# A change to a kernel

A Trainium2 kernel in raw Bass. Each change is traced through the code before it is run; then its result is given, and at the end why.

## The inputs

From the reference program:

~~~python
D_MODEL = 1024
BATCH = 1
SEQ = 256
DEPTH = 2
NORM_EPS = 1e-6
GLA_HEADS = 4
GLA_DV = D_MODEL // 8
GLA_DK = GLA_DV // 2
GLA_LOWRANK = 16
GLA_TAU = 16.0
GLA_CHUNK = 64
NSA_HEADS = 8
NSA_KV_GROUPS = 2
NSA_HEAD_DIM = D_MODEL // 16
CMP_BLOCK = 32
CMP_STRIDE = 16
CMP_HIDDEN = 4 * NSA_HEAD_DIM
SEL_BLOCK = 64
N_SELECT = 8
WINDOW = 512
Q_BLOCK = 128
D_INNER = 2 * D_MODEL
SSM_HEAD_DIM = 64
SSM_HEADS = D_INNER // SSM_HEAD_DIM
SSM_GROUPS = 4
SSM_STATE = 128
CONV_K = 4
SSM_CHUNK = 64
CONV_CH = D_INNER + 2 * SSM_GROUPS * SSM_STATE
FFN_DENSE = ((8 * D_MODEL // 3 + 127) // 128) * 128
N_EXPERTS = 8
TOP_K = 2
FFN_EXPERT = 7 * D_MODEL // 2
N_EVEN = (DEPTH + 1) // 2
N_ODD = DEPTH // 2
HYB_SPLITS = (GLA_HEADS * GLA_DK, GLA_HEADS * GLA_DK, GLA_HEADS * GLA_DV, GLA_LOWRANK, GLA_HEADS * GLA_DV,
              NSA_HEADS * NSA_HEAD_DIM, 6 * NSA_KV_GROUPS * NSA_HEAD_DIM, 3 * NSA_HEADS)
HYB_IN = sum(HYB_SPLITS)
SSM_SPLITS = (D_INNER, CONV_CH, SSM_HEADS)
def setup_inputs(seed=0):
    out = dict(first_inputs(seed))
    for name, value in second_inputs(seed + 1).items():
        if name != "x":
            out[name + "_2"] = value
    return out
def setup_inputs(seed=0):
    import zlib
    import numpy as np
    out = dict(_drawn_inputs(seed))
    spreads = {}
    factors = {'gla_gk_bias': 5.545,
     'nsa_cmp_pe': 5.256,
     'dense_mod_b': 2.887,
     'ssm_conv_b': 4.995,
     'ssm_d': 3.194,
     'moe_mod_b': 2.681,
     'gdn_norm_g_2': 8.0,
     'ffn_conv_b_2': 8.0}
    for name, (base, spread) in spreads.items():
        noise = np.random.default_rng([zlib.crc32(name.encode()), seed]).standard_normal(out[name].shape)
        drawn = base * np.exp(spread * noise) if base else spread * noise
        out[name] = __import__('jax').numpy.asarray(drawn.astype(out[name].dtype))
    for name, factor in factors.items():
        out[name] = (out[name] * factor).astype(out[name].dtype)
    return out
~~~

## The kernel

This version passes the check below. Parts that the changes do not touch are left out, as marked.

~~~python
import numpy as np
import concourse.bass as bass
from concourse import mybir
from concourse.alu_op_type import AluOpType as ALU
from contextlib import ExitStack, contextmanager
F32 = mybir.dt.float32
R32 = mybir.dt.float32r
AF = mybir.ActivationFunctionType
AX = mybir.AxisListType
D = 1024
T = 256
KC = 8
# ... lines 13 to 21 left out
NE = 8
BIG = 1e30
CAP = 128
NOWHERE = (NE + 2) * CAP
def constants():
# ... lines 27 to 65 left out
    c["place"] = np.concatenate([np.tile(np.arange(NE) * CAP, (128, 2)), NOWHERE + p[:, None] + np.array([[0, 128]]), p[:, None] % 32 == np.arange(NE)[None, :]], 1)
# ... lines 67 to 73 left out
class Signal:
    def __init__(self, book, sem, name, by=1):
        self.book, self.sem, self.name, self.by, self.n = book, sem, name, by, 0
    def up(self, event=None):
        self.n += self.by
        if event is not None:
# ... lines 80 to 83 left out
    def at(self, event):
        if self.book.counting:
            return self.sem, self.book.value.get((self.name, event), 1)
        return self.sem, self.book.value[self.name, event]
# ... lines 88 to 94 left out
class Engine:
    def __init__(self, e):
        self.e, self.passed = e, {}
    def wait_ge(self, sem, n):
        if n > self.passed.get(sem, 0):
            self.passed[sem] = n
            if self.e:
                self.e.wait_ge(sem, n)
# ... lines 103 to 113 left out
    def tensor_scalar(self, o, a, s1, op0, s2=None, op1=None):
        if not self.e:
            return DONE
        return self.e.tensor_scalar(o, a, s1, None, op0) if op1 is None else self.e.tensor_scalar(o, a, s1, s2, op0, op1)
# ... lines 118 to 161 left out
class Ring:
# ... lines 163 to 168 left out
    def take(self, key, i=None):
        if i is None:
            i, self.next = self.next, (self.next + 1) % len(self.tensors)
        was = self.book.left.get((self.name, self.now[i]), NOTHING)
        assert self.book.counting or self.now[i] is None or was is not NOTHING, (self.now[i], key)
# ... lines 174 to 211 left out
    def __init__(self, key, of, ks, cs, last, home=None, apart=0):
        self.apart = apart
        self.key, self.of, self.ks, self.cs, self.last, self.home = key, of, ks, cs, last, home
# ... lines 215 to 237 left out
class Units:
    def __init__(self, S, name, units, size, stack=None, slots=None, buffers=None, depth=NUNIT):
        c = S.c
        self.depth = depth
        self.on_gpsimd = ()
        self.S, self.name, self.units = S, name, list(units)
        self.slots = slots or c.slots
        if buffers:
            self.hi, self.lo = buffers
            return
        self.hi = c.sb(f"uh_{S.name}_{name}", [128, depth, size], stack, R32)
        self.lo = c.sb(f"ul_{S.name}_{name}", [128, depth, size], stack, R32)
# ... lines 250 to 263 left out
        u, S = self.units[n], self.S
# ... lines 265 to 269 left out
    def low_signal(self, n):
        return self.S.g if n in self.on_gpsimd else self.S.v
    def split_lo(self, e, n):
        u, S = self.units[n], self.S
        s = self.place(u)
        e.wait_ge(*S.a.at((self.name, "hi", n)))
        e.tensor_tensor(self.view(self.lo, n), u.raw(s.t), self.view(self.hi, n).bitcast(F32), ALU.subtract).then_inc(*self.low_signal(n).up((self.name, "lo", n)))
        if u.last and not u.home:
            self.slots.leave(u.key, self.low_signal(n))
    def parts(self, e, n):
        e.wait_ge(*self.low_signal(n).at((self.name, "lo", n)))
        return self.whole(self.hi, n), self.whole(self.lo, n)
    def used(self, n):
        self.S.t.mark((self.name, "used", n))
    def columns(self, e, n, hT, hTl, o, c0=0, w=128, ready=None, idle=0):
        hi, lo = self.parts(e, n)
        idle_products(self.S.c, e, o[:, 0:128], idle)
        for k in range(KC):
            if ready:
                e.wait_ge(*ready(k))
            x, y = hi[:, k, c0:c0 + w], lo[:, k, c0:c0 + w]
# ... lines 291 to 294 left out
    def rows(self, e, n, hT, hTl, o, h):
        hi, lo = self.parts(e, n)
        ks = self.units[n].ks
        hs = slice(h * 128, (h + 1) * 128)
        for i, k in enumerate(range(ks.start, ks.stop)):
            e.matmul(o, hT[:, k, hs], hi[:, i, :], k == 0, False)
            e.matmul(o, hTl[:, k, hs], hi[:, i, :], False, False)
            m = e.matmul(o, hT[:, k, hs], lo[:, i, :], False, k == KC - 1)
# ... lines 303 to 321 left out
class Kit:
# ... lines 323 to 331 left out
        slots = self.sb("slots", [128, NSLOT, SLOT])
        self.slot = [slots[:, i, :] for i in range(NSLOT)]
        self.slots = self.ring("slots", self.slot, "weights")
# ... lines 335 to 338 left out
    def sb(self, name, shape, stack=None, dt=F32):
        return (self.ctx if stack is None else stack).enter_context(self.nc.sbuf_tensor(name, list(shape), dt))
# ... lines 341 to 346 left out
    def put(self, at, name, shape, dt=F32):
# ... lines 348 to 373 left out
    def load(self, e, key, src, of, pieces=None, slots=None):
# ... lines 375 to 380 left out
    def columns(self, e, key, w, c0, n, slots=None):
        self.load(e, key, w[:, c0:c0 + n].rearrange("(k p) n -> p k n", p=128), (KC, n), slots=slots)
    def whole(self, e, key, w, slots=None):
# ... lines 384 to 386 left out
    def rows(self, e, key, w, r0, n, slots=None):
# ... lines 388 to 404 left out
def turn_tensor(c, e, S, src, ready, idle=(0, 0)):
# ... lines 406 to 440 left out
def modulated_scalar(c, e, S, name, hT, h, own_first=False):
# ... lines 442 to 472 left out
def project_tensor(c, e, S, U, hi, lo, first, tiles, ready, banks=None, begin=None, after=None):
    count = len(tiles)
    o = {}
    def one(n, h):
        u_hi, u_lo = U.parts(e, first + n)
        hs = slice(h * 128, (h + 1) * 128)
        for f, g in enumerate(tiles[n]):
# ... lines 480 to 490 left out
            for i in range(2):
                cs = slice(i * 512, (i + 1) * 512)
                m = e.matmul(o[h, i].t[:, :], lo[:, g, hs], u_hi[:, f, cs], False, end)
# ... lines 494 to 518 left out
def project_quarters(c, e, S, U, hi, lo, first, tiles, ready, banks=None, begin=None, after=None, hold=2):
    count = len(tiles)
    o = {}
    def one(n, h, i):
        u_hi, u_lo = U.parts(e, first + n)
        hs, cs = slice(h * 128, (h + 1) * 128), slice(i * 512, (i + 1) * 512)
        for f, g in enumerate(tiles[n]):
# ... lines 526 to 531 left out
            m = e.matmul(o[h, i].t[:, :], lo[:, g, hs], u_hi[:, f, cs], False, end)
# ... lines 533 to 580 left out
def first(c):
    io, K, X, xn = c.io, c.K, c.X, c.xn
    S = c.first = Stage(c, "first")
# ... lines 584 to 606 left out
        at = 0
# ... lines 608 to 631 left out
    W = io["hyb_mod_w"][0]
    src = lambda part, k, n: W[part, k * 128:(k + n) * 128, :].rearrange("(a p) n -> p a n", p=128)
# ... lines 634 to 645 left out
        at = 0
# ... lines 647 to 733 left out
        for name, slot, third, which in SIDE:
# ... lines 735 to 812 left out
    S.sync, S.tensor, S.vector, S.scalar, S.gpsimd = sync, tensor, vector, scalar, gpsimd
    return S
def hybrid(c):
    io, K, X, xn, vec, ones = c.io, c.K, c.X, c.xn, c.vec, c.ones
    F = c.first
    S = c.hyb = Stage(c, "hyb")
    v, a, t, g = S.v, S.a, S.t, S.g
    W = io["hyb_w_in"][0]
# ... lines 821 to 865 left out
    U = Units(S, "in", units, 1024, pg)
# ... lines 867 to 879 left out
    O = Units(S, "out", tile_units(("hyb_out", 0), 4, 1) + tile_units(("hyb_out", 4), 4, 1), 1024, buffers=[U.lo, c.put(45, "ul_hyb_out", [128, 3, 1024], R32)])
# ... lines 881 to 883 left out
    NU = len(U)
    LR, R, QK, V, Q, C, KV0, GT, KV1 = 0, 1, 5, 9, 13, 17, 19, 21, 22
    def heads(dst):
        for gi in range(2):
            for k in range(KC):
                yield (dst[:, k, :].rearrange("p (r g d) -> p g r d", g=2, d=64)[:, gi, :, :],
                       W[k * 128:(k + 1) * 128, 1552 + gi * 256:1552 + (gi + 1) * 256].rearrange("p (r d) -> p r d", d=64))
    def sync(e):
        c.columns(e, "hyb_r", W, 1024, 528)
        c.columns(e, "hyb_qk", W, 0, 512)
        c.columns(e, "hyb_v", W, 512, 512)
        c.load(e, "hyb_q", None, (KC, 512), heads)
        c.columns(e, "hyb_c", W, 2064, 256)
        c.columns(e, "hyb_kv", W, 2320, 256)
        c.columns(e, "hyb_kw", W, 2576, 280)
# ... lines 899 to 1516 left out
    def attention_vector(e):
# ... lines 1518 to 1538 left out
        O.split_lo(e, 0)
# ... lines 1540 to 1543 left out
        O.split_lo(e, 1)
# ... lines 1545 to 1568 left out
    def tensor(e):
        c.side_banks = bs
        for n in range(NU + AHEAD):
# ... lines 1572 to 1578 left out
        project_quarters(c, e, S, O, mh, ml, 0, [[k] for k in range(8)], lambda k: v.at(("ml", k)), [[5, 6], [7, 2]], None, out_after)
# ... lines 1580 to 1582 left out
    def scalar(e):
# ... lines 1584 to 1588 left out
        for n in range(AHEAD, NU + AHEAD):
            if n < NU:
# ... lines 1591 to 1594 left out
        e.wait_ge(*t.at(("in", "used", NU - 1)))
# ... lines 1596 to 1604 left out
    def vector(e):
# ... lines 1606 to 1608 left out
        U.split_lo(e, 0)
        modulated_low(c, e, S, hT, hTl, 1)
        U.split_lo(e, 1)
        for n in range(AHEAD, NU + AHEAD):
            if n < NU:
                U.split_lo(e, n)
# ... lines 1615 to 1622 left out
        O.split_lo(e, 2)
# ... lines 1624 to 1630 left out
        O.split_lo(e, 3)
        c.side_v.step()
        O.split_lo(e, 4)
        c.side_v.step()
        mix_vector(e, range(4, 8))
        for n in range(5, 8):
            c.side_v.step()
            O.split_lo(e, n)
# ... lines 1639 to 1645 left out
    S.sync, S.tensor, S.vector, S.scalar, S.gpsimd = sync, tensor, vector, scalar, gpsimd
# ... lines 1647 to 1668 left out
def dense(c):
    io, X, xn = c.io, c.X, c.xn
    before = c.hyb
    S = c.dense = Stage(c, "dense")
# ... lines 1673 to 1677 left out
    NU = len(units)
    U = Units(S, "w", units + down_units("dense", 22), 2048, buffers=[c.put(at, f"u{n}_dense_w", [128, 3, 2048], R32) for n, at in (("h", 86.5), ("l", 110.5))])
    EARLY = 3
# ... lines 1681 to 1687 left out
    def tensor(e):
# ... lines 1689 to 1691 left out
        for n in range(NU):
# ... lines 1693 to 1698 left out
        project_tensor(c, e, S, U, hTh, hTl, NU, [[2 * k, 2 * k + 1] for k in range(11)], lambda k: v.at(("hTl", k)))
# ... lines 1700 to 1707 left out
    def scalar(e):
        e.wait_ge(*before.v.at("attention_end"))
        for n in range(EARLY):
# ... lines 1711 to 1715 left out
        for n in range(AHEAD, len(U) + AHEAD):
            if EARLY <= n < len(U):
                U.split_hi(e, n)
            m = n - AHEAD
            if 0 <= m < NU and m % 2:
# ... lines 1721 to 1732 left out
            if m == NU:
                split_h_scalar(e, 21)
        S.a.mark("end")
    def early_vector(e):
        U.split_lo(e, 0)
    def vector(e):
# ... lines 1739 to 1745 left out
        for n in range(1, EARLY):
            U.split_lo(e, n)
        c.side_v.pace = (6, 7)
        for n in range(AHEAD, len(U) + AHEAD):
            if EARLY <= n < len(U):
                U.split_lo(e, n)
            m = n - AHEAD
            if 0 <= m < NU:
# ... lines 1754 to 1765 left out
            elif m >= NU:
                if m == NU:
# ... lines 1768 to 1775 left out
    S.early_vector, S.units, S.down = early_vector, U, NU
    S.sync, S.tensor, S.vector, S.scalar, S.gpsimd = sync, tensor, vector, scalar, gpsimd
    return S
def mamba(c):
    io, K, X, xn, vec, ones, gates = c.io, c.K, c.X, c.xn, c.vec, c.ones, c.gates
    before = c.dense
    S = c.mamba = Stage(c, "ssm")
    v, a, t, g = S.v, S.a, S.t, S.g
    W = io["ssm_w_in"][0]
    DEEP = 4
    LEAD = DEEP - 1
    EARLY = 2
# ... lines 1788 to 1826 left out
    U = Units(S, "w", units + [u for r in range(0, 16, 4) for u in tile_units(("ssm", "down", r), 4, 1)], 1024, depth=DEEP,
              buffers=[c.put(at, f"u{n}_ssm_w", [128, DEEP, 1024], R32) for n, at in (("h", 86.5), ("l", 110.5))])
# ... lines 1829 to 1851 left out
    c.made = c.nc.dram_tensor("moe_made", (NE * CAP, D), F32).ap()
# ... lines 1853 to 1855 left out
    def sync(e):
        c.columns(e, "ssm_dt", W, 5120, 32)
        for i in (4, 5, 0):
            c.columns(e, ("ssm_x", i), W, 2048 + i * 512, 512)
        for i in range(4):
            if i < 3:
                c.columns(e, ("ssm_x", i + 1), W, 2048 + (i + 1) * 512, 512)
            c.columns(e, ("ssm_z", i), W, i * 512, 512)
# ... lines 1864 to 1867 left out
    def gpsimd(e):
# ... lines 1869 to 1880 left out
        for x in range(1, NE):
            e.dma_start(c.sent[x * CAP:(x + 1) * CAP, :].rearrange("p (a n) -> p a n", n=256), bc(zero[:, :], 1, 4)).then_inc(*c.zeroed.up("zeroed"))
        e.dma_start(c.made[(NE - 1) * CAP:NE * CAP, :].rearrange("p (a n) -> p a n", n=256), bc(zero[:, :], 1, 4)).then_inc(*c.zeroed.up("zeroed"))
# ... lines 1884 to 2093 left out
        project_tensor(c, e, S, U, yh, yl, OUT, [[k] for k in range(16)], lambda k: v.at(("yl", k // 4)), [[0, 1], [2, 3]],
                       None, lambda e, n: parts(part_tensor, e, OUT + n))
        S.t.mark("end")
    def scalar(e):
        e.wait_ge(*before.t.at(("w", "used", len(before.units) - 3)))
        for n in range(EARLY):
# ... lines 2100 to 2104 left out
        for n in range(EARLY, LEAD):
# ... lines 2106 to 2113 left out
    def early_vector(e):
        for n in range(EARLY):
            U.split_lo(e, n)
    def vector(e):
        c.side_v.pace = (1, 1)
        c.side_v.until(("moe", "rows"))
        c.lead("side_end")
        enter(e)
        modulated_vector(c, e, S, "ssm", hT, hTl, 0)
        norm_vector(c, e, S, 1)
        modulated_vector(c, e, S, "ssm", hT, hTl, 1)
        modulated_low(c, e, S, hT, hTl, 0)
        modulated_low(c, e, S, hT, hTl, 1)
        for n in range(EARLY, LEAD):
            U.split_lo(e, n)
        e.wait_ge(*landed.at("consts"))
        for i in range(2):
            e.tensor_copy(dD[i * 64:(i + 1) * 64, :], drow[i * 64:(i + 1) * 64, :].rearrange("p (i two) -> p two i", two=2)[:, i, :]).then_inc(*v.up("dD"))
        for n in range(max(len(U), LAST)):
            if n + LEAD < len(U):
                U.split_lo(e, n + LEAD)
            if n < OUT:
                tile_vector(e, n)
            parts(part_vector, e, n)
        S.v.mark("end")
        c.moe.early_vector(e)
        gated_vector(c, e, S, U, "ssm", c.moe)
    S.early_vector, S.units = early_vector, U
    S.sync, S.tensor, S.vector, S.scalar, S.gpsimd = sync, tensor, vector, scalar, gpsimd
    return S
def experts(c):
    io, K, X, xn, ones, gates = c.io, c.K, c.X, c.xn, c.ones, c.gates
    before = c.mamba
    M = c.moe = Stage(c, "moe")
    again = c.again = Stage(c, "again")
    HT = c.put(98.5, "HT3", [128, KC, T])
    ph = c.above(114.5)
    PT = [c.sb(f"PTe{i}", [128, 2, 128], ph, R32) for i in range(2)]
    rw = c.sb("rw", [128, KC, 32], ph)
    L, gt = c.sb("L", [128, 2, NE], ph), c.sb("egate", [128, 2, NE], ph)
    sel, pos = c.sb("esel", [128, 2, NE], ph), c.sb("epos", [128, 2, NE], ph)
    pr = c.sb("pr", [128, 2, 2, 64], ph)
    e1_ = c.sb("e1_", [128, 2], ph)
    fl, fli = c.sb("fl", [1, 2], ph), c.sb("fli", [1, 1], ph, mybir.dt.int32)
    place = c.sb("place", [128, 18 + NE], ph)
    rank, one, sec, row, over = [c.sb(n, [128, 2, NE], ph) for n in ("erank", "eone", "esec", "erow", "eover")]
    pick, share = c.sb("epick", [128, 4, NE], ph), c.sb("eshare", [128, 4], ph)
    rowf, rowm = c.sb("erowf", [128, 4], ph), c.sb("erowm", [128, 4], ph)
    to, fro = c.sb("eto", [128, 4], ph, mybir.dt.int32), c.sb("efro", [128, 4], ph, mybir.dt.int32)
    ph.close()
    raw = c.put(40.5, "first", [128, KC, 512])
    hTh, hTl = c.put(40.5, "ehTh", [128, 28, 128], R32), c.put(54.5, "ehTl", [128, 28, 128], R32)
    XGh, XGl = c.put(106.5, "XGh", [128, KC, 128], R32), c.put(110.5, "XGl", [128, KC, 128], R32)
    XGf, Y = HT[:, 0:4, :].rearrange("p a (b s) -> p (a b) s", s=128), HT[:, 4:8, :].rearrange("p a b -> p (a b)")
    Yh, Yl = c.put(120, "eYh", [128, D], R32), c.put(102.5, "eYl", [128, D], R32)
    Pe = c.put(68.5, "Pe", [128, 2, 128])
    Lg = c.put(69.5, "Lg", [128, 2, 128])
    Xrow, Yrow = c.put(120, "Xrow", [128, D]), [HT[:, 0:4, :].rearrange("p a b -> p (a b)"), c.put(120, "Yrow1", [128, D]), c.put(102.5, "Yrow2", [128, D])]
    place_landed, sent_landed = c.event_signal("place_landed", 16), c.event_signal("moe_sent_landed", 16)
    xrow_landed, made_landed = c.event_signal("moe_xrow_landed", 16), c.event_signal("moe_made_landed", 16)
    yrow_landed = [c.event_signal(f"moe_yrow{i}_landed", 16) for i in range(3)]
    hrow = [c.put(70.5 + 2 * i, f"hrow{i}", [128, 512]) for i in range(2)]
    router_landed, norm_landed, raw_landed = c.event_signal("router_landed", 16), c.event_signal("final_norm_landed", 16), c.event_signal("raw_landed", 16)
    fn = gates[1]
    s1, s2 = c.s12["moe"]
    g = gates[GATE_SLOT["moe"]]
    RAW = ("moe", 0, 1, 1)
    raw_place = lambda: Place(None, raw[:, :, :].rearrange("p a b -> p (a b)"), NOTHING, None, raw_landed.at("raw"))
    def units_of(rest):
        out = []
        for x in range(NE):
            for j in range(7):
                for p_ in range(2):
                    for k0 in (0, 4):
                        key = ("moe", x, j, p_)
                        out.append(Unit(key, (KC, 512), slice(k0, k0 + 4), slice(0, 512), k0 > 0, raw_place if key == RAW and not rest else None))
            out += down_units(("moe", x), 28)
        return out
    U = Units(M, "w", units_of(False), 2048, buffers=[c.put(at, f"u{n}_moe_w", [128, 3, 2048], R32) for n, at in (("h", 16.5), ("l", 74.5))])
    EARLY = 1
# ... lines 2194 to 2199 stand in the diff
    def pieces(e, rest, slots):
        for x in range(NE):
            Wg, Wd = io["moe_w_gu"][0][x], io["moe_w_down"][0][x]
            for j in range(7):
                for p_ in range(2):
                    key = ("moe", x, j, p_)
                    if key == RAW and not rest:
                        before.wait_for(e, "end")
                        e.dma_start(raw[:, :, :].rearrange("p k n -> p (k n)"), Wg[7 * p_ + j]).then_inc(*raw_landed.up("raw"))
                    else:
                        c.whole(e, key, Wg[7 * p_ + j], slots)
            for r in range(0, 28, 4):
                c.whole(e, (("moe", x), "down", r), Wd[r // 4], slots)
    def placed(S, x):
        return S is again or x in (0, NE - 1)
    def gather_tensor(e, S, blk, x, step):
        if step == 1 and (S is again or x == NE - 1):
            ps = ubanks.take((S.name, "PT", x))
            e.wait_ge(*ps.was)
            e.wait_ge(*S.v.at(("Pe", x)))
            for hf in range(2):
                m = e.transpose(ps.t[:, hf * 128:(hf + 1) * 128], Pe[:, hf, :], K["ident"])
            m.then_inc(*S.t.up(("PT", x)))
        if step in (2, 3):
            k0 = 4 * (step - 2)
            ps = ubanks.take((S.name, "XG", x, k0))
            e.wait_ge(*ps.was)
            if S is M and x:
                e.wait_ge(*xrow_landed.at(("xrow", x)))
                for k in range(k0, k0 + 4):
                    m = e.transpose(ps.t[:, (k - k0) * 128:(k - k0 + 1) * 128], Xrow[:, k * 128:(k + 1) * 128], K["ident"])
                m.then_inc(*S.t.up(("XG", x, k0)))
                return
            if S is M and k0 == 0:
                idle_products(c, e, ps.t[:, 0:128], 3)
            e.wait_ge(*S.v.at(("Pe", x)))
            for k in range(k0, k0 + 4):
                for hf in range(2):
                    m = e.matmul(ps.t[:, (k - k0) * 128:(k - k0 + 1) * 128], xn[:, hf, k * 128:(k + 1) * 128], Pe[:, hf, :], hf == 0, hf == 1)
            m.then_inc(*S.t.up(("XG", x, k0)))
    def gather_vector(e, S, blk, x, step):
        if step == 0 and placed(S, x):
            e.wait_ge(*M.v.at("pos"))
            if x:
                e.wait_ge(*S.t.at(("XG", x - 1, 4)))
            for hf in range(2):
                e.tensor_scalar(Pe[:, hf, :], K["iota"][:, blk * CAP:blk * CAP + 128], pos[:, hf, x:x + 1], ALU.is_equal, sel[:, hf, x:x + 1], ALU.mult).then_inc(*S.v.up(("Pe", x)))
        if step == 2 and (S is again or x == NE - 1):
            ps = c.psum.of((S.name, "PT", x))
            e.wait_ge(*S.t.at(("PT", x)))
            if x > 1 and S is again:
                e.wait_ge(*S.t.at(("put", x - 2)))
            e.tensor_copy(PT[x % 2][:, :, :].rearrange("p h t -> p (h t)"), ps.t[:, 0:256]).then_inc(*S.v.up(("PT", x)))
            c.psum.leave((S.name, "PT", x), S.v)
        if step in (3, 4):
            k0 = 4 * (step - 3)
            ps = c.psum.of((S.name, "XG", x, k0))
            e.wait_ge(*S.t.at(("XG", x, k0)))
            if x:
                e.wait_ge(*S.v.at(("XGl", x - 1, 4)))
            else:
                e.wait_ge(*M.t.at("logits"))
            for k in range(k0, k0 + 4):
                e.tensor_scalar(XGf[:, k, :], ps.t[:, (k - k0) * 128:(k - k0 + 1) * 128], s1[:, k:k + 1], ALU.mult, s2[:, k:k + 1], ALU.add).then_inc(*S.v.up(("XGf", x, k0)))
            c.psum.leave((S.name, "XG", x, k0), S.v)
        if step == 5:
            for k0 in (0, 4):
                low_rows_vector(e, S, x, k0)
    def low_rows_vector(e, S, x, k0):
        e.wait_ge(*S.a.at(("XGh", x, k0)))
        e.tensor_tensor(XGl[:, k0:k0 + 4, :], XGf[:, k0:k0 + 4, :], XGh[:, k0:k0 + 4, :].bitcast(F32), ALU.subtract).then_inc(*S.v.up(("XGl", x, k0)))
    def gather_scalar(e, S, blk, x, step):
        if step == 5:
            if x:
                e.wait_ge(*S.t.at(("row", x - 1, 6, 1)))
            for k0 in (0, 4):
                e.wait_ge(*S.v.at(("XGf", x, k0)))
                e.activation(XGh[:, k0:k0 + 4, :], XGf[:, k0:k0 + 4, :], AF.Copy).then_inc(*S.a.up(("XGh", x, k0)))
    def hidden_tensor(e, S, x, j):
        ps = ubanks.take((S.name, "hT", x, j))
# ... lines 2280 to 2284 left out
    def hidden_scalar(e, S, x, j):
# ... lines 2286 to 2289 left out
        elif S is M:
            e.wait_ge(*S.v.at(("w", "lo", 7)))
# ... lines 2292 to 2309 left out
    def put_vector(e, S, x):
        e.wait_ge(*M.v.at("gate"))
        for hf in range(2):
# ... lines 2313 to 2320 left out
            if x == NE - 1:
                S.v.mark(("X_half", hf))
    def use_tensor(e, S, W, n):
        x, l = at(n)
        hi, lo = W.parts(e, n)
        if l < 28:
# ... lines 2327 to 2331 left out
            for i in range(4):
                k = k0 + i
                e.matmul(ps.t[:, :], XGh[:, k, :], hi[:, i, :], k == 0, False)
                e.matmul(ps.t[:, :], XGh[:, k, :], lo[:, i, :], False, False)
                m = e.matmul(ps.t[:, :], XGl[:, k, :], hi[:, i, :], False, k == KC - 1)
            m.then_inc(*S.t.up(("row", x, j, p_)))
            W.used(n)
            if p_ == 0 and k0 and j:
                hidden_tensor(e, S, x, j - 1)
            if l == 7 and x and S is again:
# ... lines 2342 to 2344 left out
        for f in range(2):
            r = 2 * d + f
            e.wait_ge(*S.v.at(("hTl", x, r // 4)))
            for i in range(2):
# ... lines 2349 to 2352 left out
                e.matmul(ps.t[:, :], hTh[:, r, :], lo[:, f, cs], False, False)
# ... lines 2354 to 2359 left out
        W.used(n)
        if d == 0:
            hidden_tensor(e, S, x, 6)
    def use_scalar(e, S, n):
        x, l = at(n)
        if l == 2 and x and S is again:
# ... lines 2366 to 2377 left out
                e.activation(hrow[j % 2][:, :], ps.t[:, :], AF.Silu).then_inc(*S.a.up(("silu", x, j)))
                c.psum.leave((S.name, "row", x, j, 0), S.a)
        elif l == 28:
            hidden_scalar(e, S, x, 6)
    def rounded_sum_scalar(e, S, x):
        for i in range(2):
            cs = slice(i * 512, (i + 1) * 512)
            e.wait_ge(*S.v.at(("Y", x, i)))
            e.activation(Yh[:, cs], Y[:, cs], AF.Copy).then_inc(*S.a.up(("Yh", x, i)))
    def low_sum_vector(e, S, x):
        for i in range(2):
            cs = slice(i * 512, (i + 1) * 512)
            e.wait_ge(*S.a.at(("Yh", x, i)))
            e.tensor_tensor(Yl[:, cs], Y[:, cs], Yh[:, cs].bitcast(F32), ALU.subtract).then_inc(*S.v.up(("Yl", x, i)))
    def use_vector(e, S, n):
        x, l = at(n)
        if l == 4 and x and S is again:
            low_sum_vector(e, S, x - 1)
        if l < 28:
            j = l // 4
            if l % 4 == 1 and j:
                hidden_vector(e, S, x, j - 1)
            if l % 4 == 3:
                ps = c.psum.of((S.name, "row", x, j, 1))
                e.wait_ge(*S.t.at(("row", x, j, 1)))
                e.wait_ge(*S.a.at(("silu", x, j)))
                e.tensor_tensor(hrow[j % 2][:, :], hrow[j % 2][:, :], ps.t[:, :], ALU.mult).then_inc(*S.v.up(("h", x, j)))
                c.psum.leave((S.name, "row", x, j, 1), S.v)
            if l == 7 and x and S is again:
                put_vector(e, S, x - 1)
            if S is M and x == NE - 1 and l in COMING_BACK:
                come_back_vector(e, COMING_BACK.index(l))
            return
        if l == 28:
            hidden_vector(e, S, x, 6)
        if l == PER - 1 and (x < NE - 1 or S is again):
            summed_vector(e, S, x)
    COMING_BACK = (12, 14, 16, 18)
    def come_back_vector(e, i):
        o = X[:, i % 2, :]
        e.wait_ge(*M.v.at("share"))
        e.wait_ge(*yrow_landed[i % 3].at(("yrow", i)))
        if i > 1:
            e.wait_ge(*M.v.at(("back", i - 2)))
        e.scalar_tensor_tensor(o, Yrow[i % 3][:, :] if i % 3 else Yrow[0], share[:, i:i + 1], o, ALU.mult, ALU.add).then_inc(*M.v.up(("back", i)))
        if i == 3:
            M.v.mark(("X", NE - 2))
    def summed_vector(e, S, x):
        e.wait_ge(*c.side.v.at(("gate", "moe")))
        if x and S is M:
            e.wait_ge(*made_landed.at(("made", x - 1)))
        else:
            e.wait_ge(*(S.t.at(("put", x - 1)) if x else M.t.at("logits")))
        for i in range(2):
            ps = c.psum.of((S.name, "Y", x, i))
            e.wait_ge(*S.t.at(("Y", x, i)))
            e.tensor_tensor(Y[:, i * 512:(i + 1) * 512], ps.t[:, :], g[:, i * 512:(i + 1) * 512], ALU.mult).then_inc(*S.v.up(("Y", x, i)))
            c.psum.leave((S.name, "Y", x, i), S.v)
    def coming(n):
        x, l = at(n)
        return (x + 1, l - 29) if 29 <= l < 35 and x + 1 < NE else None
    def round_tensor(e, S, W, blk):
        for s in range(6):
            gather_tensor(e, S, blk, 0, s)
        if S is M:
            counted_tensor(e)
        for n in range(NU):
            use_tensor(e, S, W, n)
            if coming(n):
                gather_tensor(e, S, blk, *coming(n))
        put_tensor(e, S, NE - 1)
    def round_scalar(e, S, W, blk, begun):
        for n in range(NU + AHEAD):
            if (EARLY if S is M else 0) <= n < NU:
                W.split_hi(e, n)
            if n == AHEAD - 1:
                begun(e)
            if n >= AHEAD:
                use_scalar(e, S, n - AHEAD)
                if coming(n - AHEAD):
# ... lines 2458 to 2464 stand in the diff
            if n == AHEAD and S is M:
                shared_vector(e)
            if n >= AHEAD:
                use_vector(e, S, n - AHEAD)
                if coming(n - AHEAD):
                    gather_vector(e, S, blk, *coming(n - AHEAD))
    def routed_tensor(e):
        e.wait_ge(*router_landed.at("router"))
        for hf in range(2):
            ps = c.banks.take(("moe_parts", hf))
            e.wait_ge(*ps.was)
            e.wait_ge(*M.v.at(("HT", 2 * hf)))
            for k in range(KC):
                if k == 4:
                    e.wait_ge(*M.a.at(("HT", 2 * hf + 1)))
                r = k % 4 * 32
                m = e.matmul(ps.t[r:r + 32, 0:128], rw[:, k, :], HT[:, k, hf * 128:(hf + 1) * 128], k < 4, k > 3)
            m.then_inc(*M.t.up(("parts", hf)))
        ps = c.psum.take("moe_logits", 7)
        e.wait_ge(*ps.was)
        e.wait_ge(*place_landed.at("place"))
        for hf in range(2):
            e.wait_ge(*M.v.at(("Lg", hf)))
            m = e.matmul(ps.t[:, hf * 8:hf * 8 + 8], Lg[:, hf, :], place[:, 18:18 + NE])
        m.then_inc(*M.t.up("logits"))
        ps = c.psum.take("moe_pos", 6)
        e.wait_ge(*ps.was)
        idle_products(c, e, ps.t[:, 128:256], 5)
        e.wait_ge(*M.v.at("sel"))
        e.wait_ge(*c.const_landed.at("consts"))
        e.matmul(ps.t[:, 0:8], K["before"][:, :], sel[:, 0, :])
        e.matmul(ps.t[:, 8:16], ones[:, :], sel[:, 0, :], True, False)
        e.matmul(ps.t[:, 8:16], K["before"][:, :], sel[:, 1, :], False, True).then_inc(*M.t.up("pos"))
    def counted_tensor(e):
        ps = c.psum.of("moe_pos")
        e.matmul(ps.t[:, 16:24], ones[:, :], sel[:, 0, :], True, False)
        e.matmul(ps.t[:, 16:24], ones[:, :], sel[:, 1, :], False, True).then_inc(*M.t.up("counted"))
    def routed_scalar(e):
        e.wait_ge(*M.v.at("L"))
        e.activation(L[:, :, :], L[:, :, :], AF.Exp).then_inc(*M.a.up("L"))
        for s in range(6):
            gather_scalar(e, M, 0, 0, s)
    def routed_vector(e):
        v = M.v
        for hf in range(2):
            ps = c.psum.of(("moe_parts", hf))
            e.wait_ge(*M.t.at(("parts", hf)))
            e.tensor_copy(Lg[:, hf, :], ps.t[:, 0:128]).then_inc(*v.up(("Lg", hf)))
            c.psum.leave(("moe_parts", hf), v)
        ps = c.psum.of("moe_logits")
        e.wait_ge(*M.t.at("logits"))
        e.tensor_copy(L[:, :, :].rearrange("p h e -> p (h e)"), ps.t[:, 0:16]).then_inc(*v.up())
        c.psum.leave("moe_logits", v)
        e.wait_ge(*v.now())
        e3 = lambda x: x.rearrange("p h (e j) -> p (h e) j", j=8)
        p1, p2 = pr[:, 0, :, :], pr[:, 1, :, :]
        for hf in range(2):
            lj, le = bc(L[:, hf, :], 1, 8), bc(L[:, hf, :], 2, 8)
            e.tensor_tensor(p1[:, hf, :].rearrange("p (e j) -> p e j", j=8), lj, le, ALU.is_equal).then_inc(*v.up("equal"))
            e.tensor_tensor(p2[:, hf, :].rearrange("p (e j) -> p e j", j=8), lj, le, ALU.is_gt).then_inc(*v.up())
        e.tensor_reduce(e1_[:, :], L[:, :, :], ALU.max).then_inc(*v.up("max"))
        e.wait_ge(*v.at("equal"))
        e.wait_ge(*c.const_landed.at("consts"))
        e.tensor_tensor(p1, p1, bc(K["tie"][:, :], 1, 2), ALU.mult).then_inc(*v.up("tied"))
        e.wait_ge(*v.at("max"))
        e.tensor_tensor(L[:, :, :], L[:, :, :], bc(e1_[:, :], 2, 8), ALU.subtract).then_inc(*v.up("L"))
        e.wait_ge(*v.at("tied"))
        e.tensor_tensor(p1, p1, p2, ALU.add).then_inc(*v.up())
        e.wait_ge(*v.now())
        e.tensor_reduce(rank[:, :, :].rearrange("p h e -> p (h e)"), e3(p1), ALU.add).then_inc(*v.up("rank"))
        e.wait_ge(*v.now())
        e.tensor_scalar(sel[:, :, :], rank[:, :, :], 1.5, ALU.is_lt).then_inc(*v.up("sel"))
        ps = c.psum.of("moe_pos")
        e.wait_ge(*M.t.at("pos"))
        e.tensor_copy(pos[:, :, :].rearrange("p h e -> p (h e)"), ps.t[:, 0:16]).then_inc(*v.up("pos"))
        gather_vector(e, M, 0, 0, 0)
        U.split_lo(e, 1)
        for s in range(1, 4):
            gather_vector(e, M, 0, 0, s)
        low_rows_vector(e, M, 0, 0)
        gather_vector(e, M, 0, 0, 4)
        low_rows_vector(e, M, 0, 4)
    def shared_vector(e):
        v = M.v
        ps = c.psum.of("moe_pos")
        e.wait_ge(*M.t.at("counted"))
        e.tensor_reduce(fl[:, 0:1], ps.t[0:1, 16:24], ALU.max).then_inc(*v.up())
        c.psum.leave("moe_pos", v)
        e.wait_ge(*v.now())
        e.tensor_scalar(fl[:, 1:2], fl[:, 0:1], CAP + 0.5, ALU.is_gt).then_inc(*v.up())
        e.tensor_scalar(one[:, :, :], rank[:, :, :], 0.5, ALU.is_lt).then_inc(*v.up())
        e.wait_ge(*place_landed.at("place"))
        for hf in range(2):
            e.tensor_scalar(over[:, hf, :], pos[:, hf, :], CAP - 0.5, ALU.is_gt, place[:, 16 + hf:17 + hf], ALU.mult).then_inc(*v.up())
        e.tensor_tensor(row[:, :, :].rearrange("p h e -> p (h e)"), pos[:, :, :].rearrange("p h e -> p (h e)"), place[:, 0:16], ALU.add).then_inc(*v.up())
        e.wait_ge(*v.now())
        e.tensor_copy(fli[:, :], fl[:, 1:2]).then_inc(*v.up("flag"))
        e.tensor_tensor(sec[:, :, :], sel[:, :, :], one[:, :, :], ALU.subtract).then_inc(*v.up())
        e.tensor_tensor(row[:, :, :], row[:, :, :], over[:, :, :], ALU.max).then_inc(*v.up())
        e.wait_ge(*v.now())
        for i, w in enumerate((one, sec)):
            e.tensor_tensor(pick[:, 2 * i:2 * i + 2, :], row[:, :, :], w[:, :, :], ALU.mult).then_inc(*v.up())
        e.wait_ge(*v.now())
        e.tensor_reduce(rowf[:, :], pick[:, :, :], ALU.add).then_inc(*v.up())
        e.wait_ge(*v.now())
        e.tensor_copy(to[:, :], rowf[:, :]).then_inc(*v.up("to"))
        e.tensor_scalar(rowm[:, :], rowf[:, :], float((NE - 1) * CAP), ALU.min).then_inc(*v.up())
        e.wait_ge(*v.now())
        e.tensor_copy(fro[:, :], rowm[:, :]).then_inc(*v.up("fro"))
        e.wait_ge(*M.a.at("L"))
        e.tensor_tensor(gt[:, :, :], sel[:, :, :], L[:, :, :], ALU.mult).then_inc(*v.up())
        e.wait_ge(*v.now())
        e.tensor_reduce(e1_[:, :], gt[:, :, :], ALU.add).then_inc(*v.up())
        e.wait_ge(*v.now())
        e.reciprocal(e1_[:, :], e1_[:, :]).then_inc(*v.up())
        e.wait_ge(*v.now())
        e.tensor_tensor(gt[:, :, :], gt[:, :, :], bc(e1_[:, :], 2, 8), ALU.mult).then_inc(*v.up("gate"))
        e.wait_ge(*v.now())
        for i, w in enumerate((one, sec)):
            e.tensor_tensor(pick[:, 2 * i:2 * i + 2, :], gt[:, :, :], w[:, :, :], ALU.mult).then_inc(*v.up())
        e.wait_ge(*v.now())
        e.tensor_reduce(share[:, :], pick[:, :, :], ALU.add).then_inc(*v.up("share"))
    def second(e, signals, otherwise=None):
        e.wait_ge(*M.v.at("flag"))
        return e.only_if(fli[0:1, 0:1], [s.at("end") for s in signals], otherwise)
    def sync(e):
        pieces(e, False, c.slots)
        with second(e, slots_again.landings):
            M.wait_for(e, "end")
            pieces(e, True, slots_again)
        for s in slots_again.landings:
            s.mark("end")
    def gpsimd(e):
        before.wait_for(e, "end")
        e.memset(rw[:, :, :], 0.0).then_inc(*M.g.up("rw"))
        e.wait_ge(*M.g.at("rw"))
        e.dma_start(rw[:, :, 0:NE], io["moe_router"][0].rearrange("(k p) e -> p k e", p=128)).then_inc(*router_landed.up("router"))
        e.dma_start(place[:, :], c.cn["place"]).then_inc(*place_landed.up("place"))
        e.dma_start(fn[:, :], io["final_norm"].partition_broadcast(128)).then_inc(*norm_landed.up("norm"))
        e.wait_ge(*c.zeroed.at("zeroed"))
        e.wait_ge(*M.v.at("to"))
        for i in range(4):
            e.scatter_rows(c.sent[:, :], to[:, i:i + 1], xn[:, i % 2, :]).then_inc(*sent_landed.up("sent"))
        e.wait_ge(*sent_landed.at("sent"))
        def fetch(x):
# ... lines 2610 to 2621 stand in the diff
        e.wait_ge(*M.t.at(("XG", NE - 1, 4)))
        for i in range(4):
            if i > 2:
                e.wait_ge(*M.v.at(("back", i - 3)))
            e.gather_rows(Yrow[i % 3][:, :] if i % 3 else Yrow[0], c.made[:, :], fro[:, i:i + 1]).then_inc(*yrow_landed[i % 3].up(("yrow", i)))
        M.g.mark("end")
        again.g.mark("end")
    def turned_half(e, S, sig, dve):
        e.wait_ge(*c.side.v.at(("mod", "moe", "cols")))
        for n in ((0, 2) if dve else (1, 3)):
            h, k0 = n // 2, n % 2 * 4
            hs = slice(h * 128, (h + 1) * 128)
            ps = c.psum.of((S.name, "turned", n))
            e.wait_ge(*S.t.at(("turned", n)))
            for k in range(4):
                o, i = HT[:, k0 + k, hs], ps.t[:, k * 128:(k + 1) * 128]
                if dve:
                    e.tensor_scalar(o, i, s1[:, k0 + k:k0 + k + 1], ALU.mult, s2[:, k0 + k:k0 + k + 1], ALU.add).then_inc(*sig.up(("HT", n)))
                else:
                    e.activation(o, i, AF.Identity, scale=s1[:, k0 + k:k0 + k + 1], bias=s2[:, k0 + k:k0 + k + 1]).then_inc(*sig.up(("HT", n)))
            c.psum.leave((S.name, "turned", n), sig)
    def tensor(e):
        turn_tensor(c, e, M, xn, [M.v.at(("xn", 0)), M.v.at(("xn", 1))], (6, 6))
        routed_tensor(e)
        round_tensor(e, M, U, 0)
        M.t.mark("end")
        with second(e, [again.t]):
            M.wait_for(e, "end")
            round_tensor(e, again, U2, 1)
        again.t.mark("end")
    def early_vector(e):
        for n in range(EARLY):
            U.split_lo(e, n)
    def scalar(e):
        e.wait_ge(*before.t.at(("y", 7)))
        for n in range(EARLY):
            U.split_hi(e, n)
        norm_scalar(c, e, M, [before.v.at(("X", h)) for h in range(2)])
        before.wait_for(e, "end")
        turned_half(e, M, M.a, False)
        round_scalar(e, M, U, 0, routed_scalar)
        begun = M.a.n
        def last_sum():
            M.a.n = begun
            rounded_sum_scalar(e, M, NE - 1)
            M.a.mark("end")
        with second(e, [again.a], last_sum):
            last_sum()
            M.wait_for(e, "end")
            round_scalar(e, again, U2, 1, lambda e: [gather_scalar(e, again, 1, 0, s) for s in range(6)])
            rounded_sum_scalar(e, again, NE - 1)
        again.a.mark("end")
        e.wait_ge(*again.v.at("end"))
        norm_scalar(c, e, again, [M.v.at(("X_half", h)) for h in range(2)])
    def vector(e):
        norm_vector(c, e, M, 1)
        before.wait_for(e, "end")
        turned_half(e, M, M.v, True)
        round_vector(e, M, U, 0, routed_vector)
        begun = M.v.n
        def last_put():
            M.v.n = begun
            summed_vector(e, M, NE - 1)
            low_sum_vector(e, M, NE - 1)
            put_vector(e, M, NE - 1)
            M.v.mark("end")
        with second(e, [again.v], last_put):
            last_put()
            M.wait_for(e, "end")
            round_vector(e, again, U2, 1, lambda e: [gather_vector(e, again, 1, 0, s) for s in range(6)])
            low_sum_vector(e, again, NE - 1)
            put_vector(e, again, NE - 1)
        again.v.mark("end")
        e.wait_ge(*norm_landed.at("norm"))
        for h in range(2):
            e.wait_ge(*again.a.at(("rst", h)))
            e.scalar_tensor_tensor(X[:, h, :], X[:, h, :], c.rst[:, h:h + 1], fn[:, :], ALU.mult, ALU.mult).then_inc(*again.v.up(("X", h)))
    M.sync, M.tensor, M.vector, M.scalar, M.gpsimd = sync, tensor, vector, scalar, gpsimd
    M.result = again
    M.early_vector = early_vector
    return M
def layer(c, l):
    io, K, X, xn, ones, vec = c.io, c.K, c.X, c.xn, c.ones, c.vec
    before = c.again if l == 0 else c.layer0
    S, F = Stage(c, f"layer{l}"), Stage(c, f"layer{l}_ffn")
# ... lines 2707 to 2717 left out
    def at(kb, name, shape, dt=F32):
        return c.put(B + kb, f"{name}{l}", shape, dt)
# ... lines 2720 to 2752 left out
    NU = len(units)
# ... lines 2754 to 2756 left out
    U = Units(S, "in", units, 1024, buffers=(Uh, Ul))
# ... lines 2758 to 2762 left out
    FU.on_gpsimd = (0,)
    ROWS = {5 + 2 * h: h for h in range(2)}
    EARLY, FFN_EARLY, LEAD = 2, 3, 2
# ... lines 2766 to 2841 left out
    columns_landed, tables_landed, rows_landed, S.rows2_landed = [c.event_signal(f"{n}{l}_landed", 16) for n in ("columns", "tables", "norm1_rows", "norm2_rows")]
# ... lines 2843 to 2856 left out
    def gpsimd(e):
# ... lines 2858 to 2882 left out
        for n in FU.on_gpsimd:
            FU.split_lo(e, n)
# ... lines 2885 to 3173 left out
    def part_vector(e, what, *i):
# ... lines 3175 to 3315 left out
        if what == "out_lo":
            e.wait_ge(*t.at(("PX", 6, 1)))
            e.wait_ge(*t.at(("s", 1, 1, 2)))
            O.split_lo(e, i)
# ... lines 3320 to 3466 left out
    def tensor(e):
        turn_tensor(c, e, S, X, [in_ready(h, i) for h in range(2) for i in range(2)], (2, 6) if l else (0, 0))
        for n in range(LAST):
            if n < NU:
                tile_tensor(e, n)
            parts(part_tensor, e, n)
        project_quarters(c, e, S, O, mh, ml, 0, [[k] for k in range(8)], lambda k: v.at(("ml", k)), None,
                       lambda e: mix_tensor(e, range(4)), lambda e, n: mix_tensor(e, range(4, 8) if n == 2 else ()))
# ... lines 3475 to 3488 left out
    def early_scalar(e):
# ... lines 3490 to 3495 left out
        for n in range(EARLY):
            U.split_hi(e, n)
    def early_vector(e):
# ... lines 3499 to 3502 left out
        for n in range(EARLY):
            U.split_lo(e, n)
    def ffn_place_free(e, n):
        e.wait_ge(*t.at(("in", "used", NU - 1)))
# ... lines 3507 to 3511 left out
    def scalar(e):
# ... lines 3513 to 3516 left out
        for n in range(LAST):
            if EARLY <= n + LEAD < NU:
                U.split_hi(e, n + LEAD)
            if n < NU:
# ... lines 3521 to 3566 left out
    def vector(e):
# ... lines 3568 to 3571 left out
        for n in range(LAST):
            if EARLY <= n + LEAD < NU:
                U.split_lo(e, n + LEAD)
            if n in PARTS_FIRST:
                parts(part_vector, e, n)
            if n < NU:
# ... lines 3578 to 3583 left out
        for n in range(2, 5):
            O.split_lo(e, n)
        mix_vector(e, range(4, 8))
        for n in range(5, 8):
            O.split_lo(e, n)
        normed_vector(e, "X", O, F, f"ln1{l}", hF, hFl)
        for n in FU.on_gpsimd:
            e.wait_ge(*g.at(("ffn", "lo", n)))
        for n in range(1, FFN_EARLY):
            FU.split_lo(e, n)
        for n in range(FFN_EARLY, len(FU) + AHEAD):
            if n < len(FU):
                FU.split_lo(e, n)
# ... lines 3597 to 3622 left out
    S.hT, S.hTl = hT, hTl
    S.x_event, S.ffn, S.early_vector, S.early_scalar, S.early_gpsimd = "X2", FU, early_vector, early_scalar, early_gpsimd
    S.sync, S.tensor, S.vector, S.scalar, S.gpsimd = sync, tensor, vector, scalar, gpsimd
# ... lines 3626 to 3654 left out
    for engine in (sync, tensor, vector, scalar, gpsimd):
# ... lines 3656 to 3679 left out
def laid_out(name, a):
    if name in ("hyb_mod_w", "dense_mod_w", "ssm_mod_w", "moe_mod_w"):
        a = a.reshape(1, D, 3, D).transpose(0, 2, 3, 1)
    elif name == "moe_w_gu":
        a = a.reshape(NE, KC, 128, 14, 512).transpose(0, 3, 2, 1, 4).reshape(1, NE, 14, 128, KC * 512)
    elif name == "moe_w_down":
        a = a.reshape(NE, 7, 4, 128, D).transpose(0, 1, 3, 2, 4).reshape(1, NE, 7, 128, 4 * D)
    return np.ascontiguousarray(a)
def kernel(**inputs):
# ... lines 3689 to 3692 left out
    for n in NAMES:
        a = laid_out(n, np.asarray(inputs[n]))
        arrays["in_" + n] = a
        io[n] = nc.dram_tensor("in_" + n, a.shape, mybir.dt.float32, kind="ExternalInput").ap()
# ... lines 3697 to 3703 left out
~~~

## The check

Each version is built for the chip and then run in the instruction-level simulator with its race detector on. The run must end, and the outputs must be finite and agree with the reference within bounds. A version can fail by a data race, a semaphore race, a deadlock, NaN or inf, wrong values, a read of memory that it has not written, or a refusal by the build. The simulator fills memory that was never written with NaN and refuses most reads of bytes that still belong to an earlier tile.

## Change 1, to the kernel above

~~~diff
--- before.py
+++ after.py
@@ -2194,6 +2194,8 @@
     slots_again = c.ring("slots_again", c.slot, "again_weights")
     U2 = Units(again, "w", units_of(True), 2048, None, slots_again, (U.hi, U.lo))
     NU, PER = len(U), 42
+    SHARED = (7, 13, 21, 27)
+    U.on_gpsimd = tuple(x * 42 + l for x in range(1, NE) for l in SHARED[:2 if x == NE - 1 else 4])
     dbanks, ubanks = c.pool(range(6, 8)), c.pool(range(6))
     def at(n):
         return n // PER, n % PER
@@ -2458,7 +2460,7 @@
                     gather_scalar(e, S, blk, *coming(n - AHEAD))
     def round_vector(e, S, W, blk, begun):
         for n in range(NU + AHEAD):
-            if (EARLY + 1 if S is M else 0) <= n < NU:
+            if (EARLY + 1 if S is M else 0) <= n < NU and n not in W.on_gpsimd:
                 W.split_lo(e, n)
             if n == AHEAD - 1:
                 begun(e)
@@ -2610,12 +2612,20 @@
             if x > 1:
                 e.wait_ge(*M.t.at(("XG", x - 1, 4)))
             e.dma_start(Xrow[:, :], c.sent[x * CAP:(x + 1) * CAP, :]).then_inc(*xrow_landed.up(("xrow", x)))
+        def shared_low(e, n):
+            e.wait_ge(*M.v.at(("w", "lo", n - 1)))
+            U.split_lo(e, n)
         fetch(1)
         for x in range(NE - 1):
+            if x:
+                for l in SHARED:
+                    shared_low(e, x * PER + l)
             if x + 2 < NE:
                 fetch(x + 2)
             e.wait_ge(*M.v.at(("Y", x, 1)))
             e.dma_start(c.made[x * CAP:(x + 1) * CAP, :], Y).then_inc(*made_landed.up(("made", x)))
+        for l in SHARED[:2]:
+            shared_low(e, (NE - 1) * PER + l)
         e.wait_ge(*made_landed.at(("made", NE - 2)))
         e.wait_ge(*M.v.at("fro"))
         e.wait_ge(*M.v.at(("XGl", NE - 1, 4)))
~~~

### Trace

1. The hunks, in order.
   - Hunk 1 adds `SHARED = (7, 13, 21, 27)` and fills `U.on_gpsimd`. It selects units 49, 55, 63, 69 of expert 1, likewise through expert 6, and 301, 307 of expert 7: 26 units.
   - Hunk 2 drops those units from the Vector loop.
   - Hunk 3 adds `shared_low` to GpSimd's stream. It waits on `M.v`, then writes `U.lo` and raises `M.g`. The calls sit before `fetch(x + 2)` for x = 1..6, and before the row gathers for expert 7.

2. Do the two lists agree? An expert has 7·2·2 + 14 = 42 units, so `PER` matches `x * 42 + l`. The loop covers x = 1..6 with four units and the tail covers 294 + 7 and 294 + 13. Each skipped unit is produced exactly once. The special units 0 and 1 are outside the set. `U2` is a separate object and keeps `on_gpsimd = ()`, so the second round still splits everything on Vector.

3. Do consumers wait on the new producer? `parts` waits on `self.low_signal(n).at((self.name, "lo", n))`, which picks `S.g` for unit 49, and `split_lo` raises that same event. The printed direct Vector-event user, `S.v.at(("w", "lo", 7))`, concerns expert 0, which stays on Vector. The new `M.v.at(("w", "lo", n - 1))` names 48, 54, 62, 68 and, at the end, 300 and 306; none is in the set. Closed.

4. May a weight slot be reloaded too early? Local units 7, 13, 21, 27 are all odd, hence `k0 = 4` and `last`. For 49, GpSimd now performs `self.slots.leave(u.key, self.low_signal(n))`, while Vector read the other half of the slot for unit 48. An `M.g` release alone would not cover that read. The line `e.wait_ge(*M.v.at(("w", "lo", n - 1)))` precedes the subtract, so the release implies that both reads have ended. Scalar's read of the second half is covered by the wait on `("w", "hi", n)`.

5. Is the split buffer free? Depth is 3, so 49 occupies index 1, last used by 46. The body of `split_hi`, including any wait for `used`, is left out. `split_lo` itself waits only for `hi`, so its reuse order already passed through Scalar and does not come from Vector's program order. The printed link carries over unchanged. The next writer of index 1 is 52, which Vector starts after its `hi`; tensor's use of 49 follows the `M.g` wait. No printed ordering is lost.

6. Is the operand legal? The subtract reads SBUF raw weights and SBUF `hi`, and writes SBUF `lo`; no PSUM is touched, which the Trainium skill forbids GpSimd. The cross-core hazard between consecutive Pool instructions that the skill describes needs one to read partitions another core wrote. This elementwise operation keeps its partitions, and its inputs come from DMA and Scalar. Sharing the port with Vector costs time only.

7. Can GpSimd's order deadlock? At x = 0 it does `fetch(2)`, waits `Y(0,1)`, and sends `made(0)`. At x = 1 it takes 49, 55, 63, 69, then `fetch(3)`, which waits for `XG(2,4)`. That product is step 3 of `coming`, at local unit 32, later than 27. Xrow 2 was fetched at x = 0. Vector's `Y(1)` needs `made(0)`, already issued. The middle trip x = 4 repeats this; x = 6 has no fetch and sends `made(6)`.

8. What about the tail? GpSimd takes 301 and 307 before the gathers, while Vector waits for `yrow 0` in its use of local unit 12. Unit 307 needs `lo` 306, which Vector splits earlier, at loop index 306, before it uses 306 at `306 + AHEAD`. Its `hi` comes from Scalar, whose printed work up to there needs no `back` event. So 307 finishes and the gather follows. Gather 3 alone waits for `back 0`. No cycle.

9. Was some other order carried by the removed Vector waits? The printed readers have their own: the product waits for `row` and `silu`, hidden operands wait for `hTl`, `Y` waits for tensor. Tensor formerly gained a Vector count at 49; units 48 and 50 still give neighbouring counts. The heads of `hidden_tensor` and `use_tensor` are left out.

10. Are the semaphores sound? `M.g` is raised only by GpSimd, and DMA completions use their own signals. `M.g.mark("end")` follows all 26 additions, so the second round's `M.wait_for` covers them.

11. No fault was found. The riskiest access is the slot reload after a GpSimd release, closed by the wait on `lo, n - 1`. The forecast is a pass, with the omitted lines as remaining risk.

Verdict before the run: it passes the check (chance of passing: 85 in 100).

### Result

The version passed the check. It also gave the right result on a Trainium2 chip.

## Why change 1 passed

A near version failed with a data race:

~~~text
RaceCondition: Single-core race (core 0)
WRITE(slots) without proper synchronization with prior op READ(slots) which is Pool instruction #148, but this WRITE is only synchronized with Pool instructions through #137. The current op is SDMA packets on HWDGE queue of SP (qSPDynamicHW) engines 0,1,2,3,4,5,6,7,8,9,10,11,12,13,14,15 (#98 on engine 0).
Prior Instruction I-29362 :  PL TensorTensor wait:S[moe_scalar]>=83 out=[dt.float32r@ul_moe_w_set:[[6144, 128], [1, 2048]]] in=[dt.float32@slots_set+4224:[[12672, 128], [1, 2048]], dt.float32@uh_moe_w_set:[[6144, 128], [1, 2048]]] op=AluOpType.subtract  update:S[moe_gpsimd]++1
[cut]
~~~

From that version to this one:

~~~diff
--- before.py
+++ after.py
@@ -2195,5 +2195,5 @@
     U2 = Units(again, "w", units_of(True), 2048, None, slots_again, (U.hi, U.lo))
     NU, PER = len(U), 42
-    SHARED = (6, 13, 20, 27)
+    SHARED = (7, 13, 21, 27)
     U.on_gpsimd = tuple(x * 42 + l for x in range(1, NE) for l in SHARED[:2 if x == NE - 1 else 4])
     dbanks, ubanks = c.pool(range(6, 8)), c.pool(range(6))
@@ -2613,9 +2613,12 @@
                 e.wait_ge(*M.t.at(("XG", x - 1, 4)))
             e.dma_start(Xrow[:, :], c.sent[x * CAP:(x + 1) * CAP, :]).then_inc(*xrow_landed.up(("xrow", x)))
+        def shared_low(e, n):
+            e.wait_ge(*M.v.at(("w", "lo", n - 1)))
+            U.split_lo(e, n)
         fetch(1)
         for x in range(NE - 1):
             if x:
                 for l in SHARED:
-                    U.split_lo(e, x * PER + l)
+                    shared_low(e, x * PER + l)
             if x + 2 < NE:
                 fetch(x + 2)
@@ -2623,5 +2626,5 @@
             e.dma_start(c.made[x * CAP:(x + 1) * CAP, :], Y).then_inc(*made_landed.up(("made", x)))
         for l in SHARED[:2]:
-            U.split_lo(e, (NE - 1) * PER + l)
+            shared_low(e, (NE - 1) * PER + l)
         e.wait_ge(*made_landed.at(("made", NE - 2)))
         e.wait_ge(*M.v.at("fro"))
~~~

The easiest place to break is the reuse of a weight slot. Two units share one slot, and only the second, with `k0 > 0`, runs `self.slots.leave(u.key, self.low_signal(n))`. One signal must therefore stand for both halves' reads.

With `SHARED = (7, 13, 21, 27)` every GpSimd unit is odd within its expert, so it is the releasing half. GpSimd's own read is covered by its release. Vector's read of the first half is covered by `e.wait_ge(*M.v.at(("w", "lo", n - 1)))`, taken before the subtract.

The near version used 6 and 20, which are first halves. There Vector's split of 7 or 21 released the slot on `S.v`, and nothing tied that to GpSimd's read. The message matches: the Pool subtract reads `slots_set+4224` for 2048 elements. With a row of 12672, that is likely the start of the second of three 4224-element slots, a first half. The SP DMA that overwrites `slots` was ordered with Pool only through #137, not #148.

That near version also lacked the wait for 13 and 27, where a Pool release would not cover Vector's read; this is likely a second race, not run separately. The rule, that a release must follow every reader, comes from the code and the message.

The trace in hindsight. Step 4 decided it: it asked whether the release covers both halves, found all four local units odd and `last`, and closed Vector's read with the wait on `lo, n - 1`. Recounted: 6·4 + 2 = 26 units; 42 per expert; 301 and 307 for the last expert; `coming` step 3 at local unit 32. 

Step 5 rested on the left-out body of `split_hi`, step 9 partly on left-out heads, and step 10 on the left-out `wait_for`. The pass settles those for the simulator on the paths that ran, and the separate chip run gave right values.

To carry over. When one of two readers of a shared buffer moves to another engine, check which reader issues the release and that its signal implies the other reader has finished. Check this for each half of the buffer.
